# A change to a kernel

A Trainium2 kernel in raw Bass. Each change is traced through the code before it is run; then its result is given, and at the end why.

## The inputs

From the reference program:

~~~python
D_MODEL = 1024
BATCH = 1
SEQ = 256
DEPTH = 2
D_FF = 2816
RWKV_HEADS = 8
RWKV_HEAD_DIM = 64
RWKV_WIDTH = RWKV_HEADS * RWKV_HEAD_DIM
RWKV_DECAY_RANK = 32
RWKV_A_RANK = 32
RWKV_GATE_RANK = 96
MLSTM_HEADS = 4
MLSTM_HEAD_DIM = 128
MLSTM_WIDTH = MLSTM_HEADS * MLSTM_HEAD_DIM
MLSTM_CONV = 4
MLSTM_CHUNK = 128
RWKV_COLS = 3 * RWKV_WIDTH + RWKV_DECAY_RANK + RWKV_A_RANK + RWKV_GATE_RANK
MLSTM_COLS = 4 * MLSTM_WIDTH + 2 * MLSTM_HEADS
GATE_COLS = 2 * D_MODEL
N_IN = RWKV_COLS + MLSTM_COLS + GATE_COLS
RMS_EPS = 1e-6
RWKV_GN_EPS = 64e-5
MLSTM_NORM_EPS = 1e-5
L2_EPS = 1e-12
kernel_name = 'hybrid_rwkv7_mlstm_macaron_adaln'
~~~

The reference program's inputs, by name, type and shape:

~~~text
x: float32 [1, 256, 1024]
c: float32 [1, 1024]
ada_w: float32 [2, 1024, 9216]
ada_b: float32 [2, 9216]
norm_g: float32 [2, 3, 1024]
ffn_w_in: float32 [2, 2, 1024, 5632]
ffn_w_out: float32 [2, 2, 2816, 1024]
mix_w_in: float32 [2, 1024, 5800]
rwkv_mu: float32 [2, 1696]
rwkv_w0: float32 [2, 512]
rwkv_w_up: float32 [2, 32, 512]
rwkv_a0: float32 [2, 512]
rwkv_a_up: float32 [2, 32, 512]
rwkv_g_up: float32 [2, 96, 512]
rwkv_k_k: float32 [2, 512]
rwkv_k_a: float32 [2, 512]
rwkv_r_k: float32 [2, 8, 64]
rwkv_ln_g: float32 [2, 512]
rwkv_ln_b: float32 [2, 512]
mlstm_conv_w: float32 [2, 4, 1024]
mlstm_conv_b: float32 [2, 1024]
mlstm_gate_b: float32 [2, 8]
mlstm_ln_g: float32 [2, 512]
branch_w_rwkv: float32 [2, 512, 1024]
branch_w_mlstm: float32 [2, 512, 1024]
mix_w_out: float32 [2, 1024, 1024]
final_g: float32 [1024]
~~~

## The kernel

This version passes the check below. Parts that the changes do not touch are left out, as marked.

~~~python
from contextlib import ExitStack
import numpy as np
import concourse.bass as bass
from concourse import mybir
F32 = mybir.dt.float32
ALU = mybir.AluOpType
ACT = mybir.ActivationFunctionType
AXX = mybir.AxisListType.X
P = 128
D = 1024
KT = D // P
T = 256
# ... lines 13 to 15 left out
NC = FF // P
# ... lines 17 to 19 left out
SLOT = 3 * D
# ... lines 21 to 46 left out
N_PROJ = len(PROJ)
U_GATES = NC + N_PROJ
# ... lines 49 to 57 left out
    last, places, held, had = [-1] * RING_CELLS, [], [], []
# ... lines 59 to 81 left out
def pair_before(label, buffers):
    i, at = PAIR_NAMES.index(label), 2 if buffers else 1
    return next((PAIR_NAMES[n] for n in reversed(range(i)) if PAIRS[n][at] == PAIRS[i][at]), None)
# ... lines 85 to 98 stand in the diff
UNITS = 4
def ada_blocks(l, half):
    if half == 0:
# ... lines 102 to 121 left out
    before, done = 0.0, []
# ... lines 123 to 145 left out
    def step(self, label=None, layer=None):
        self.count += 1
        if label is not None:
            key = (self.layer if layer is None else layer, label)
            assert key not in self.labels, key
            self.labels[key] = self.count
        return self.sem, 1
    def close(self):
        self.numbers[self.name] = self.labels
    def at(self, l, label):
        if self.known is None:
            return self.sem, 1
        return self.sem, self.known[(l, label)]
    def last(self, l=None):
        return self.sem, self.count
def trunk(nc, numbers, x_in, c_in, ada_w, ada_b, norm_g, ffn_w_in, ffn_w_out, mix_w_in, rwkv_mu, rwkv_w0,
          rwkv_w_up, rwkv_a0, rwkv_a_up, rwkv_g_up, rwkv_k_k, rwkv_k_a, rwkv_r_k, rwkv_ln_g, rwkv_ln_b,
          conv_w, conv_b, gate_b, mlstm_ln_g, branch_r, branch_m, w_out, final_g, out):
    with ExitStack() as ctx:
# ... lines 165 to 168 left out
        def view(flat, *shape):
            names = "abcd"[:len(shape)]
            return flat.rearrange("p (" + " ".join(names) + ") -> p " + " ".join(names),
                                  **dict(zip(names, shape)))
        x = sb("x", [P, KT, T])
        xn = sb("xn", [P, TT, D])
        hT = sb("hT", [P, KT, T])
        ring = sb("ring", [P, RING_CELLS * 1024])
        ada_stage = sb("ada_stage", [P, 2, 4, BLOCK])
        ada_acc = sb("ada_acc", [P, 2, BLOCK])
        ada_turn = sb("ada_turn", [P, BLOCK])
# ... lines 180 to 220 left out
        arena = sb("arena", [P, 16128])
        taken = [0]
        t_sums = view(y_both[:, :, :].rearrange("p a b -> p (a b)"), 4, 4, P)
        def carve(*shape):
            size = int(np.prod(shape))
            flat = arena[:, taken[0]:taken[0] + size]
# ... lines 227 to 282 left out
        ada_first = view(arena[:, 2048:2048 + 6 * 4 * BLOCK], 6, 4, BLOCK)
        out_sums = view(arena[:, 6144:6144 + 3 * 2048], 3, 4, 4, P)
        merged_sums = view(arena[:, 3072:5120], 4, 4, P)
        final_diag = view(raw[:, :, :].rearrange("p a b -> p (a b)")[:, 0:D], KT, P)
# ... lines 287 to 293 stand in the diff
        y_tmp = layer_sets[0][0][2]
        branch_gates = view(ada_stage[:, :, :, :].rearrange("p a b c -> p (a b c)"), KT, 2, T)
        merged = view(xn[:, :, :].rearrange("p a b -> p (a b)"), KT, T)
        yn_r = xn[:, :, 0:512]
        yn_m = xn[:, :, 512:1024]
        ps = ctx.enter_context(nc.psum_tensor("ps", [P, 8, 512], F32))
        def quad(b):
            return view(ps[:, b, :], 4, P)
        def duo(b):
            return view(ps[:, b, :], 2, T)
        slot_full = [sem(f"slot_full{s}") for s in range(FULLS)]
        slot_free = sem("slot_free")
# ... lines 306 to 325 left out
        PE = Steps("pe_done", numbers, sem("pe_done"))
        DV = Steps("dve_done", numbers, sem("dve_done"))
        AC = Steps("act_done", numbers, sem("act_done"))
        PO = Steps("pool_done", numbers, sem("pool_done"))
        def slot(l, use, size=SLOT):
            at = 1024 * RING[l * USES + use][0]
            return ring[:, at:at + size]
# ... lines 333 to 336 left out
        def landed(l, use):
            u = l * USES + use
            return full_of(l, use), 16 * sum(FILL[n % USES] for n in range(u % FULLS, u + 1, FULLS))
        def tile_weights(l, place):
            b, at = place
            return view(slot(l, NC + b, 8 * WIDE[b]), 8, WIDE[b])[:, :, at:at + P]
        def pair_weights(l, label):
            _, _, _, top, bottom = PAIRS[PAIR_NAMES.index(label)]
            if bottom is None:
# ... lines 346 to 351 stand in the diff
            if label == "gates 1":
                return in_parts, in_parts[:, 3, :]
# ... lines 354 to 379 left out
        def _(sp):
            waited = [0]
            def room(l, use):
                u, before = l * USES + use, RING[l * USES + use][1]
                if before >= 0:
                    sp.wait_ge(slot_free, before + 1)
# ... lines 386 to 412 left out
            for l in range(DEPTH):
# ... lines 414 to 423 left out
                for ct in range(KT):
                    use = U_GATES + ct
                    room(l, use)
                    for n, col in enumerate((C_GR, C_GM)):
                        sp.dma_start(view(slot(l, use, 2048), 2, 8, P)[:, n],
                                     win[:, :, col + ct * P:col + ct * P + P]).then_inc(full_of(l, use), 16)
# ... lines 430 to 452 left out
        def _(po):
# ... lines 454 to 485 left out
            po.tensor_tensor(view(quarters_of[:, :], NH, 32), ident[:, 64:68].unsqueeze(2).broadcast_to([P, NH, 32]),
                             ident[:, 96:100].unsqueeze(2).broadcast_to([P, NH, 32]), ALU.add).then_inc(*PO.step())
# ... lines 488 to 517 left out
            for l in range(DEPTH):
                for half in range(2):
                    if half:
                        po.wait_ge(*PE.at(l, "num"))
                        po.memset(xf[32:64, :, 0:32], 0.0).then_inc(*PO.step())
                        po.memset(xf[96:128, :, 0:32], 0.0).then_inc(*PO.step(f"xf {l}"))
                    for n, (layer, col) in enumerate(ada_blocks(l, half)):
                        for h in range(UNITS):
                            v = ADA_BEFORE[l, half] * UNITS + n * UNITS + h
                            po.wait_ge(ada_done, 4 * (v + 1) if v < 2 else 16 + 2 * (v - 1))
                            if v == 0:
                                po.wait_ge(*landed(0, up_use(0, 1)))
# ... lines 530 to 534 left out
        def _(ac):
            def act(out_, in_, func, label=None, **kw):
                nc.scalar.activation(out_, in_, func, **kw).then_inc(*AC.step(label))
# ... lines 538 to 559 left out
            def ffn(l, half, before):
                nc.scalar.preload_act_table(ACT.Silu)
                for s in range(STEPS):
# ... lines 563 to 586 left out
                    nc.scalar.activation(part[:, 0, :], ps[:, bank_x, 0:256], ACT.Copy).then_inc(x_copied, 1)
# ... lines 588 to 590 left out
                    nc.scalar.activation(part[:, 1, :], ps[:, bank_x, 0:256], ACT.Copy).then_inc(x_copied, 1)
                    ac.wait_ge(z_products, 2 * i + 1)
                    nc.scalar.activation(part[:, 2, :], ps[:, bank_z, 0:256], ACT.Copy).then_inc(z_copied, 1)
                    ac.wait_ge(x_products, 3 * i + 3)
                    nc.scalar.activation(part[:, 3, :], ps[:, bank_x, 0:256], ACT.Copy).then_inc(x_copied, 1)
# ... lines 596 to 645 left out
            for l in range(DEPTH):
# ... lines 647 to 652 left out
                def raw_tiles(first, bank, label):
                    ac.wait_ge(*PE.at(l, label))
                    act(raw[:, first:first + 2, 1:T + 1], duo(bank), ACT.Copy, label)
                def conv_tiles(first, bank, label):
                    ac.wait_ge(*PE.at(l, label))
                    act(conv_in[:, first:first + 2, 3:T + 3], duo(bank), ACT.Copy, label)
                def first_of(label):
                    bank = PAIRS[PAIR_NAMES.index(label)][1]
                    ac.wait_ge(*PE.at(l, f"{label} bank"))
# ... lines 662 to 673 stand in the diff
                    for n, (dst, rows) in enumerate(((sw, RB_W0), (aa, RB_A0))):
                        for q in range(2):
                            p = 2 * g + q
                            act(dst[:, q, :], duo(6 + n)[:, q, :], ACT.Sigmoid, f"sigmoids {g}" if n and q else None,
# ... lines 678 to 743 left out
                for b in range(2):
                    ac.wait_ge(*PE.at(l, f"state {b}"))
                    act(c_aug[:, 2 * b:2 * b + 2, :], duo(4 + b)[:, :, 0:129], ACT.Copy, f"state {b}")
                ac.wait_ge(*PE.at(l, "o 1"))
                act(sig_o[:, 2:4, :], duo(1), ACT.Sigmoid, "o 1")
                first_of("gates 0")
                ac.wait_ge(*DV.at(l, "m variance"))
# ... lines 751 to 759 stand in the diff
                    act(dst[:, :, 0:64], view(ps[:, 0, :], 8, 64), ACT.Copy)
                    act(dst[64:128, :, 64:128], view(ps[0:64, 1, :], 8, 64), ACT.Copy)
                    act(dst[0:64, :, 64:128], view(ps[64:128, 1, :], 8, 64), ACT.Copy, f"turned {name}")
                def copied(label, bank):
                    ac.wait_ge(*PE.at(l, label))
                    act(px[:, 0], view(ps[:, bank, :], 16, 32), ACT.Copy, label)
                def power(label):
                    ac.wait_ge(*PE.at(l, label))
                    for g in range(2):
# ... lines 769 to 791 stand in the diff
                    act(az[:, 8 * g:8 * g + 8, 0:64], view(ps[:, g, :], 8, 64), ACT.Copy, "turned a" if g else None)
                ac.wait_ge(*PE.at(l, "xo"))
                act(xf[0:32, :, 32:64], view(ps[0:32, 2, :], 16, 32), ACT.Copy, "xo")
                for h in range(2):
# ... lines 796 to 815 stand in the diff
                        ac.wait_ge(*DV.at(l, f"out parts {p - 1}"))
                    act(out_parts[:, 7, :], ps[:, 2 * p, 0:P], ACT.Copy, f"out first {p}")
# ... lines 818 to 840 left out
        def _(dv):
            V = nc.vector
            def link(l, ins, label=None):
                ins.then_inc(*DV.step(label))
                dv.wait_ge(*DV.last(l))
            def free(ins, label=None):
                ins.then_inc(*DV.step(label))
# ... lines 848 to 962 left out
            def ffn_down(l, half):
                t_sums_of(l, half, 1)
                for p in range(PAIRS_FF - 2):
                    dv.wait_ge(*PE.at(l, f"sums read {half} {p}"))
# ... lines 967 to 996 left out
            def residual(l, half, name):
# ... lines 998 to 1016 left out
                dv.wait_ge(*PE.at(l, f"sums read {half} {PAIRS_FF - 1}"))
# ... lines 1018 to 1023 left out
            def token_sums(l, name):
                dv.wait_ge(*PO.at(None, "constants"))
                x11, x12, x21, x22 = (hT[:, k:k + 4, t:t + P] for k in (0, 4) for t in (0, P))
                t1, t2, t3, t4 = (t_sums[:, n] for n in range(4))
                for k in (0, 1, 2, 4, 6):
                    dv.wait_ge(*AC.at(l, f"hT {name} {k}"))
                dv.wait_ge(*DV.at(l, f"hT {name} 7"))
                done = t_sums_done(l, name)
                V.tensor_tensor(t1, x12, x11, ALU.subtract).then_inc(t_summed, 1)
                V.tensor_tensor(t3, x22, x12, ALU.subtract).then_inc(t_summed, 1)
                dv.wait_ge(t_summed, done - 3)
                V.tensor_tensor(t2, x22, t1, ALU.subtract).then_inc(t_summed, 1)
                dv.wait_ge(t_summed, done - 1)
                V.tensor_tensor(t4, x21, t2, ALU.subtract).then_inc(t_summed, 1)
            def weight_sums(l, half, p, late):
# ... lines 1039 to 1042 left out
                a11, a12, a21, a22 = (w[:, k:k + 4, g, :] for g in range(2) for k in (0, 4))
                s1, s2, s3, s4 = (w_sums[:, p % 2, n] for n in range(4))
                if not late:
                    dv.wait_ge(*landed(l, up_use(half, p)))
                    V.tensor_tensor(s1, a21, a22, ALU.add).then_inc(w_summed, 1)
                    V.tensor_tensor(s3, a11, a21, ALU.subtract).then_inc(w_summed, 1)
                    return
                dv.wait_ge(w_summed, done + 1)
                V.tensor_tensor(s2, s1, a11, ALU.subtract).then_inc(w_summed, 1)
                dv.wait_ge(w_summed, done + 3)
                V.tensor_tensor(s4, a12, s2, ALU.subtract).then_inc(w_summed, 1)
            def down_sums(l, half, p):
                done = 4 * SUMS_BEFORE[l, half, "down", p]
                w = down_weights(l, half, p)
                a11, a21, a12, a22 = (w[:, c, d] for c in range(2) for d in range(2))
                s1, s2, s3, s4 = (d_sums[:, p % 2, n] for n in range(4))
                dv.wait_ge(*landed(l, down_use(half, p)))
                V.tensor_tensor(s1, a21, a22, ALU.add).then_inc(w_summed, 1)
                V.tensor_tensor(s3, a11, a21, ALU.subtract).then_inc(w_summed, 1)
                dv.wait_ge(w_summed, done + 1)
                V.tensor_tensor(s2, s1, a11, ALU.subtract).then_inc(w_summed, 1)
                dv.wait_ge(w_summed, done + 3)
                V.tensor_tensor(s4, a12, s2, ALU.subtract).then_inc(w_summed, 1)
            def t_sums_of(l, half, batch):
# ... lines 1067 to 1069 left out
                if batch == 2:
                    dv.wait_ge(slot_free, l * USES + down_use(half, 2) + 1)
# ... lines 1072 to 1074 left out
                t1, t2, t3, t4 = (dst[:, :, n, :] for n in range(4))
                done = t_hid_done(l, half, first)
                V.tensor_tensor(t1, b12, b11, ALU.subtract).then_inc(h_summed, 1)
                V.tensor_tensor(t3, b22, b12, ALU.subtract).then_inc(h_summed, 1)
                dv.wait_ge(h_summed, done - 3)
                V.tensor_tensor(t2, b22, t1, ALU.subtract).then_inc(h_summed, 1)
                dv.wait_ge(h_summed, done - 1)
                V.tensor_tensor(t4, b21, t2, ALU.subtract).then_inc(h_summed, 1)
# ... lines 1083 to 1163 left out
            for l in range(DEPTH):
# ... lines 1165 to 1180 left out
                sets = layer_sets[l]
                def shift(cur, prev, mu, dst, label, scratch):
                    link(l, V.tensor_tensor(scratch, prev, cur, ALU.subtract))
# ... lines 1184 to 1190 stand in the diff
                    free(V.tensor_tensor(t1, x12, x11, ALU.subtract), "in t1")
                    free(V.tensor_tensor(t3, x22, x12, ALU.subtract))
                    dv.wait_ge(*DV.at(l, "in t1"))
                    link(l, V.tensor_tensor(t2, x22, t1, ALU.subtract))
                    free(V.tensor_tensor(t4, x21, t2, ALU.subtract), "in t sums")
                def pair(label, dst):
                    bank = PAIRS[PAIR_NAMES.index(label)][1]
                    sums, first = parts_of(label)
                    both = view(ps[:, bank:bank + 2, :].rearrange("p a b -> p (a b)"), 8, P)
# ... lines 1200 to 1210 left out
                def pair_sums(label):
# ... lines 1212 to 1214 left out
                    for use in pair_uses(label):
                        dv.wait_ge(*landed(l, use))
                    a, b = pair_weights(l, label)
                    a11, a12, a21, a22 = a[:, 0:4, :], a[:, 4:8, :], b[:, 0:4, :], b[:, 4:8, :]
                    s1, s2, s3, s4 = (in_sums[:, buffer, n] for n in range(4))
                    dv.wait_ge(*DV.last(l))
                    free(V.tensor_tensor(s1, a21, a22, ALU.add), f"s1 {label}")
                    free(V.tensor_tensor(s3, a11, a21, ALU.subtract))
# ... lines 1223 to 1228 stand in the diff
                    if label is not None:
                        dv.wait_ge(*AC.at(l, label))
                    for i in (first, first + 1):
# ... lines 1232 to 1249 left out
                def prep_first(g):
# ... lines 1251 to 1253 left out
                    if g:
                        dv.wait_ge(slot_free, HELD_BEFORE[l] + 1)
# ... lines 1256 to 1365 left out
                dv.wait_ge(*PE.at(l, "num"))
                num = ps[:, 4:8, :].rearrange("p a (b c) -> p (a b) c", b=2)
# ... lines 1368 to 1373 left out
                for c in range(2):
                    free(V.tensor_tensor(ym4[:, c], num[:, 4 * c:4 * c + 4, 0:128],
                                         stat[:, 2, 4 * c:4 * c + 4].unsqueeze(2).broadcast_to([P, 4, P]),
                                         ALU.mult), "num read" if c else None)
# ... lines 1378 to 1385 stand in the diff
                        dv.wait_ge(*AC.at(l, "o 1"))
                    free(V.scalar_tensor_tensor(y_m[:, h, :], duo(4 + h // 2)[:, h % 2, :],
# ... lines 1388 to 1397 left out
                def flat(a):
# ... lines 1399 to 1414 left out
                def masked_mk(g):
                    dv.wait_ge(*PE.at(l, f"kr {g}"))
                    for h in range(2):
                        free(V.tensor_tensor(mk[:, 8 * g + h:8 * g + 8:2, :], view(ps[:, 4 + h, :], 4, P),
                                             mask_t[:, 1:3, :].rearrange("p m n -> p (m n)").unsqueeze(1)
                                             .broadcast_to([P, 4, P]), ALU.mult), f"kr {g}" if h else None)
                dv.wait_ge(*PE.at(l, "n"))
                masked(px[:, 0], "n16", 0)
                dv.wait_ge(*DV.last(l))
                flipped("nt16", pt, px[:, 0])
# ... lines 1425 to 1451 stand in the diff
                                         mask_t[:, 0, :].unsqueeze(1).broadcast_to([P, 8, 64]), ALU.mult),
                         "mrb" if h else None)
# ... lines 1454 to 1459 stand in the diff
                free(V.tensor_tensor(by_chunk(gt_s), ps[:, 2:4, 0:256].rearrange("p c (q n) -> p c q n", q=4),
                                     by_chunk(diag), ALU.add), "gt")
                dv.wait_ge(*PE.at(l, "qt"))
                for g in range(2):
                    free(V.tensor_tensor(qt[:, 4 * g:4 * g + 4].rearrange("p e (c n) -> p c e n", c=2),
# ... lines 1465 to 1476 stand in the diff
                link(l, V.tensor_copy(y_q[:, :, :, 1], view(ps[:, 5, :], 2, 4, 64)), "y")
                y_heads = yn_r.rearrange("p a (b c) -> p a b c", b=8)
# ... lines 1479 to 1490 left out
                t1, t2, t3, t4 = (merged_sums[:, n] for n in range(4))
                def out_weight_sums(p):
                    use = U_OUT + p
                    w = view(slot(l, use, 2048), 8, 2, P)
                    a11, a12, a21, a22 = (w[:, k:k + 4, g, :] for g in range(2) for k in (0, 4))
                    s1, s2, s3, s4 = (out_sums[:, p, n] for n in range(4))
                    dv.wait_ge(*landed(l, use))
                    free(V.tensor_tensor(s1, a21, a22, ALU.add), f"out s1 {p}")
                    free(V.tensor_tensor(s3, a11, a21, ALU.subtract), f"out s3 {p}")
                    dv.wait_ge(*DV.at(l, f"out s1 {p}"))
# ... lines 1501 to 1523 left out
                for p in range(3):
                    both = view(ps[:, 2 * p:2 * p + 2, :].rearrange("p a b -> p (a b)"), 8, P)
# ... lines 1526 to 1563 left out
        def _(pe):
            def mm(out_, lhsT, rhs, start=True, stop=True, **kw):
                return nc.tensor.matmul(out_, lhsT, rhs, start=start, stop=stop, **kw)
# ... lines 1567 to 1575 left out
            def ahead(l, name, w0, w1, w2):
                pe.wait_ge(*DV.at(l, f"factors {name}"))
                for n, w in enumerate((w0, w1, w2)):
                    for k in range(KT):
# ... lines 1580 to 1588 left out
                        if n == k == 0:
                            last.then_inc(slot_free, 1)
                return last
            def hT_ready(l, name, k):
                pe.wait_ge(*(AC if k in (0, 1, 2, 4, 6) else DV).at(l, f"hT {name} {k}"))
# ... lines 1594 to 1605 left out
            def ffn(l, half, name, before):
                n0 = steps_before(l, half)
                owed = [False]
                def used(ins, k):
                    if k == 0 and owed[0]:
                        ins.then_inc(slot_free, 1)
                        owed[0] = False
                def up(s):
                    w = up_weights(l, half, 0)
                    if s == 0:
                        pe.wait_ge(*landed(l, up_use(half, 0)))
# ... lines 1617 to 1628 left out
                def up_pair(p):
                    w = up_weights(l, half, p)
                    x11, x12, x21, x22 = (lambda j, k=k, t=t: hT[:, k + j, t:t + P] for k in (0, 4) for t in (0, P))
                    a11, a12, a21, a22 = (w[:, k:k + 4, g, :] for g in range(2) for k in (0, 4))
                    t1, t2, t3, t4 = (lambda j, n=n: t_sums[:, n, j, :] for n in range(4))
                    s1, s2, s3, s4 = (w_sums[:, p % 2, n] for n in range(4))
                    summed, i = 4 * SUMS_BEFORE[l, half, "up", p], pairs_before(l, half, p)
                    bank_x, bank_w, bank_z = up_banks(p)
                    pe.wait_ge(*landed(l, up_use(half, p)))
# ... lines 1638 to 1646 left out
                    product(bank_x, a11, x11, first=True).then_inc(x_products, 1)
# ... lines 1648 to 1651 left out
                    product(bank_x, s2, t2).then_inc(x_products, 1)
                    product(bank_z, s1, t1, first=True).then_inc(z_products, 1)
                    pe.wait_ge(x_copied, 3 * i + 2)
                    product(bank_x, s3, t3).then_inc(x_products, 1)
                    pe.wait_ge(w_summed, summed + 4)
                    pe.wait_ge(z_copied, i + 1)
                    product(bank_z, s4, x22, final=True).then_inc(z_products, 1)
                    pe.wait_ge(x_copied, 3 * i + 3)
                    product(bank_x, a22, t4, final=True).then_inc(gu_ready, 1)
# ... lines 1661 to 1673 left out
                def down_product(number, p):
                    w = down_weights(l, half, p)
                    a11, a21, a12, a22 = (w[:, c, d] for c in range(2) for d in range(2))
                    b11, b12, b21, b22 = (hidT[:, 2 * p + c, t:t + P] for c in range(2) for t in (0, P))
                    s1, s2, s3, s4 = (d_sums[:, p % 2, n] for n in range(4))
                    t1, t2, t3, t4 = (t_hid[p][:, n, :] for n in range(4))
                    bank, a, b, sums = {1: (0, a11, b11, 0), 6: (1, s2, t2, 3), 7: (2, s3, t3, 2), 5: (3, s1, t1, 1),
                                        2: (4, a12, b21, 0), 3: (5, s4, b22, 4), 4: (6, a22, t4, 0)}[number]
                    if number == 1:
                        pe.wait_ge(*landed(l, down_use(half, p)))
                        pe.wait_ge(h_summed, t_hid_done(l, half, p))
                    if sums:
                        pe.wait_ge(w_summed, 4 * SUMS_BEFORE[l, half, "down", p] + sums)
# ... lines 1687 to 1690 left out
                    if sums == 4:
                        last.then_inc(*PE.step(f"sums read {half} {p}"))
                    if p == PAIRS_FF - 1 and sums != 4:
                        last.then_inc(*PE.step(f"P{number} {half}"))
                    elif number == 4:
                        last.then_inc(slot_free, 1)
# ... lines 1697 to 1770 left out
            for l in range(DEPTH):
# ... lines 1772 to 1774 left out
                owed = [False]
                def block_of(b):
                    use = NC + b
                    pe.wait_ge(*landed(l, use))
                    return view(slot(l, use, 8 * WIDE[b]), 8, WIDE[b])
                def product(out_, w, cols, tokens=None, after=False):
                    for k in range(KT):
# ... lines 1782 to 1787 left out
                        if k == 0 and owed[0]:
                            last.then_inc(slot_free, 1)
# ... lines 1790 to 1795 left out
                def pair(label, begin=True, end=True):
                    _, bank, buffer, _, _ = PAIRS[PAIR_NAMES.index(label)]
                    for use in pair_uses(label):
                        pe.wait_ge(*landed(l, use))
                    a, b = pair_weights(l, label)
                    both = view(ps[:, bank:bank + 2, :].rearrange("p a b -> p (a b)"), 8, P)
                    def halves(w, k):
                        return lambda j: w[:, k + j, :]
                    def one(place, w, x_):
                        for j in range(4):
                            last = mm(both[:, place, :], w(j), x_(j), start=(j == 0), stop=(j == 3))
                            if j == 0 and owed[0]:
                                last.then_inc(slot_free, 1)
# ... lines 1809 to 1815 stand in the diff
                            pe.wait_ge(*DV.at(l, pair_before(label, False)))
                        one(0, halves(a, 0), x11)
                        one(1, halves(a, 4), x21)
                        pe.wait_ge(*DV.at(l, "in t sums"))
                        one(3, halves(b, 4), t4)
                        pe.wait_ge(*DV.at(l, f"sums {label}"))
                        one(2, s3, t3).then_inc(*PE.step(f"{label} bank"))
                    if not end:
                        return
                    one(4, s2, t2)
# ... lines 1826 to 1845 stand in the diff
                    for q in range(2):
                        p = 2 * g + q
                        for n, rows in enumerate((slice(0, 32), slice(32, 64))):
                            last = mm(duo(6 + n)[:, q, :], up_wa[rows, p * P:p * P + P], low_wa[rows, :])
# ... lines 1850 to 1982 left out
                last.then_inc(*PE.step("num"))
# ... lines 1984 to 2181 left out
                last.then_inc(*PE.step("y"))
                pe.wait_ge(*AC.at(l, "low g"))
                for b in range(2):
# ... lines 2185 to 2191 stand in the diff
                            last = turn(duo(2 + b)[:, p % 2, t * P:t * P + P], yn_r[:, t, p * P:p * P + P])
                    last.then_inc(*PE.step(f"y turned {b}"))
                def branch(n, j, y, label):
                    use = U_BRANCH + 2 * n + j // 2
                    if j % 2 == 0:
                        pe.wait_ge(*landed(l, use))
                    w = view(slot(l, use, 2048), 4, 512)
                    for i in range(2):
                        at = (2 * j + i) % 4 * P
                        for k in range(4):
                            last = mm(duo(4 + j)[:, i, :], w[:, k, at:at + P], y[:, k, :], start=(k == 0),
                                      stop=(k == 3))
                            if i == k == 0 and owed[0]:
                                last.then_inc(slot_free, 1)
                                owed[0] = False
                    last.then_inc(*PE.step(f"{label} {j}"))
# ... lines 2208 to 2215 stand in the diff
                        y_turned(0)
                        y_turned(1)
                pe.wait_ge(*DV.at(l, "y_r"))
# ... lines 2219 to 2221 left out
                def out_pair(p):
                    w = view(slot(l, U_OUT + p, 2048), 8, 2, P)
                    both = view(ps[:, 2 * p:2 * p + 2, :].rearrange("p a b -> p (a b)"), 8, P)
                    a11, a12, a21, a22 = (w[:, k:k + 4, g, :] for g in range(2) for k in (0, 4))
                    return both, a11, a12, a22, *(out_sums[:, p, n] for n in range(4))
                def seventh(out_, a, b, label=None):
                    for k in range(4):
                        last = mm(out_, a[:, k, :], b[:, k, :], start=(k == 0), stop=(k == 3))
                        if k == 0 and owed[0]:
                            last.then_inc(slot_free, 1)
# ... lines 2232 to 2235 left out
                t1, t2, t3, t4 = (merged_sums[:, n] for n in range(4))
                pe.wait_ge(*DV.at(l, "merge 1"))
                for p in range(3):
                    both, a11, a12, a22, s1, s2, s3, s4 = out_pair(p)
                    pe.wait_ge(*landed(l, U_OUT + p))
                    seventh(both[:, 0, :], a11, m11)
                pe.wait_ge(*DV.at(l, "out t1"))
                for p in range(2):
                    both, a11, a12, a22, s1, s2, s3, s4 = out_pair(p)
                    pe.wait_ge(*DV.at(l, f"out s1 {p}"))
                    seventh(both[:, 5, :], s1, t1)
                pe.wait_ge(*DV.at(l, "merge 3"))
                for p in range(3):
                    both, a11, a12, a22, s1, s2, s3, s4 = out_pair(p)
                    seventh(both[:, 1, :], a12, m21)
                    pe.wait_ge(*DV.at(l, "out t3"))
                    pe.wait_ge(*DV.at(l, f"out s3 {p}"))
                    seventh(both[:, 2, :], s3, t3)
                    pe.wait_ge(*DV.at(l, "out t4"))
                    seventh(both[:, 3, :], a22, t4, f"out bank {p}")
                    if p == 2:
                        pe.wait_ge(*DV.at(l, "out s1 2"))
                        seventh(both[:, 5, :], s1, t1)
                    pe.wait_ge(*DV.at(l, "out t2"))
                    pe.wait_ge(*DV.at(l, f"out s2 {p}"))
                    seventh(both[:, 4, :], s2, t2)
                    pe.wait_ge(*DV.at(l, f"out s4 {p}"))
# ... lines 2263 to 2265 left out
                pe.wait_ge(*landed(l, U_OUT + 3))
                for i in range(2):
                    for k in range(KT):
                        last = mm(duo(6)[:, i, :], w[:, k, i * P:i * P + P], merged[:, k, :], start=(k == 0),
                                  stop=(k == KT - 1))
                        if k == 0 and owed[0]:
                            last.then_inc(slot_free, 1)
# ... lines 2273 to 2311 left out
~~~

## The check

Each version is built for the chip and then run in the instruction-level simulator with its race detector on. The run must end, and the outputs must be finite and agree with the reference within bounds. A version can fail by a data race, a semaphore race, a deadlock, NaN or inf, wrong values, a read of memory that it has not written, or a refusal by the build. The simulator fills memory that was never written with NaN and refuses most reads of bytes that still belong to an earlier tile. The race detector takes semaphore waits and drains, with what follows from them, as order. Queue order serves between TensorE's matmuls and transposes, except in the row-tile case below; on another engine it does not order a compute instruction's write after an earlier compute instruction's read, whatever the distance. It also counts as data races, when nothing orders them, two engines on one PSUM bank and 32-partition quadrant, reads included; two matmuls from different row tiles of one tiling mode into one bank and quadrant; and two Pool instructions in which different Q7 cores both read or both write the same 16 partitions, the cores being counted from each operand's start partition. A wait on an engine's compute instruction covers its earlier compute instructions. Most reads of SBUF or PSUM bytes last written under another tensor's name are refused, padding included.

## Change 1, to the kernel above

~~~diff
--- before.py
+++ after.py
@@ -85,14 +85,13 @@
 def pair_uses(label):
     _, _, _, top, bottom = PAIRS[PAIR_NAMES.index(label)]
     return [U_GATES + top] if bottom is None else [NC + b for b in sorted({top[0], bottom[0]})]
-GATE_PLACES = (("num", 5), ("n", 8), ("a", 8), ("b", 8), ("c", 8), ("d", 8), ("e", 8), ("f", 9), ("h", 7),
-               ("i", 4), ("j", 5), ("k", 5), ("tail", 13))
-GATE_BANK = (2, 3, 6, 7, 6, 7, 6, 7)
-def gate_steps(place):
-    first = 32
-    for name, n in GATE_PLACES:
+SEVENTHS = (("num", 4), ("n", 3), ("a", 4), ("b", 3), ("c", 4), ("d", 3), ("e", 4), ("f", 3), ("h", 4), ("i", 3),
+            ("j", 4), ("k", 3))
+def gate_sevenths(place):
+    first = 0
+    for name, n in SEVENTHS:
         if name == place:
-            return range(first, first + n)
+            return [(2 + s // 7, s % 7) for s in range(first, first + n)]
         first += n
 BLOCK = 512
 WIDE_BLOCK = 1024
@@ -287,7 +286,7 @@
         scaled = view(arena[:, 0:KT * (T + 1)], KT, T + 1)
         quarters = view(xn[:, :, :].rearrange("p a b -> p (a b)"), 2, 4, 2, P)
         in_sums = view(ada_stage[:, :, :, :].rearrange("p a b c -> p (a b c)"), 2, 4, 4, P)
-        in_t_sums = view(arena[:, 3072:5120], 4, 4, P)
+        in_t_sums = [view(flat, 4, P) for flat in (ada_acc[:, 0, :], ada_acc[:, 1, :], ada_turn[:, :], arena[:, 15616:16128])]
         in_parts = view(xn[:, 1, 0:5 * P], 5, P)
         gate_parts = view(xn[:, 0, 0:4 * P], 4, P)
         shift_tmp = view(xn[:, 0, 0:512], 2, T)
@@ -346,6 +345,10 @@
                 w = view(slot(l, U_GATES + top, 2048), 2, 8, P)
                 return w[:, 0], w[:, 1]
             return tile_weights(l, top), tile_weights(l, bottom)
+        def gate_blocks(l, ct):
+            flat = slot(l, U_GATES + ct)
+            w, more = view(flat[:, 0:2048], 2, 2, 4, P), view(flat[:, 2048:3072], 2, 4, P)
+            return w[:, 0, 0], w[:, 0, 1], w[:, 1, 0], w[:, 1, 1], more[:, 0], more[:, 1]
         def parts_of(label):
             if label == "gates 0":
                 return gate_parts, gate_parts[:, 3, :]
@@ -662,12 +665,12 @@
                     if pair_before(label, False) is not None:
                         ac.wait_ge(*DV.at(l, pair_before(label, False)))
                     act(parts_of(label)[1], ps[:, bank, 0:P], ACT.Copy, f"{label} first")
-                def gates(place):
-                    for s in gate_steps(place):
-                        if s % 16 == 15:
-                            ct = s // 16
-                            ac.wait_ge(*PE.at(l, f"gates {ct}"))
-                            act(branch_gates[:, ct], duo(GATE_BANK[ct]), ACT.Sigmoid, f"gates {ct}")
+                def gate_first(ct):
+                    ac.wait_ge(*PE.at(l, f"gates {ct} bank"))
+                    act(gate_parts[:, 3, :], ps[:, 6, 0:P], ACT.Copy, f"gates {ct} first")
+                def gate_sigmoid(ct):
+                    ac.wait_ge(*DV.at(l, f"gates {ct}"))
+                    act(branch_gates[:, ct], branch_gates[:, ct], ACT.Sigmoid, f"gates {ct}")
                 def sigmoids(g):
                     ac.wait_ge(*PE.at(l, f"up w {g}"))
                     ac.wait_ge(*PE.at(l, f"up {g}"))
@@ -751,9 +754,8 @@
                 act(stat[:, 1, 0:8], stat[:, 1, 0:8], ACT.Sqrt, "m deviation", scale=1.0 / P, bias=eps[:, 2:3])
                 first_of("gates 1")
                 for ct in range(2):
-                    ac.wait_ge(*DV.at(l, f"gates {ct}"))
-                    act(branch_gates[:, ct], branch_gates[:, ct], ACT.Sigmoid, f"gates {ct}")
-                gates("num")
+                    gate_sigmoid(ct)
+                gate_first(2)
                 def turned(name):
                     ac.wait_ge(*PE.at(l, f"turned {name}"))
                     dst = {"v": v_tm, "b": b_tm, "k": k_tm}[name].rearrange("p q t c -> p (q t) c")
@@ -769,23 +771,22 @@
                         if g:
                             ac.wait_ge(*DV.at(l, f"{label} 1"))
                         act(px[:, 0, 8 * g:8 * g + 8], view(ps[:, 2 + g, :], 8, 64)[:, :, 0:32], ACT.Copy, f"{label} {g}")
-                gates("n")
                 ac.wait_ge(*DV.at(l, "x 1"))
                 copied("p2", 2)
                 ac.wait_ge(*DV.at(l, "o32"))
                 act(o64.rearrange("p (e h) n -> p h e n", h=2),
                     ps[:, 0:2, :].rearrange("p h (e n) -> p h e n", n=64)[:, :, :, 0:32], ACT.Copy, "o64")
-                gates("a")
+                gate_sigmoid(2)
+                gate_first(3)
                 power("px 4")
                 turned("v")
-                gates("b")
                 power("px 8")
-                gates("c")
-                gates("d")
+                gate_sigmoid(3)
+                gate_first(4)
                 copied("g32", 3)
-                gates("e")
+                gate_sigmoid(4)
+                gate_first(5)
                 turned("b")
-                gates("f")
                 copied("g64", 3)
                 for g in range(2):
                     ac.wait_ge(*PE.at(l, "turned a"))
@@ -796,20 +797,20 @@
                     ac.wait_ge(*PE.at(l, "z0"))
                     act(az[:, h::2, 64:128], view(ps[:, 4 + h, :], 8, 64), ACT.Copy, "z0" if h else None)
                 turned("k")
-                gates("h")
+                gate_sigmoid(5)
+                gate_first(6)
                 for n, bank in ((0, 3), (1, 2)):
                     ac.wait_ge(*PE.at(l, f"uz {n}"))
                     act(uz[:, 8 * n:8 * n + 8:2, :], quad(bank), ACT.Copy, f"uz {n}")
-                gates("i")
                 ac.wait_ge(*PE.at(l, "h"))
                 h_c = h_s.rearrange("p (q c) n -> p c q n", q=4)
                 act(h_c[:, 0::2], view(ps[:, 0, :], 2, 4, 64), ACT.Copy)
                 act(h_c[:, 1], view(ps[:, 1, 0:256], 4, 64), ACT.Copy, "h")
-                gates("j")
-                gates("k")
+                gate_sigmoid(6)
+                gate_first(7)
+                gate_sigmoid(7)
                 ac.wait_ge(*DV.at(l, "r variance"))
                 act(stat[:, 1, 0:16], stat[:, 1, 0:16], ACT.Sqrt, "r deviation", scale=1.0 / 64, bias=eps[:, 1:2])
-                gates("tail")
                 for p in range(3):
                     ac.wait_ge(*PE.at(l, f"out bank {p}"))
                     if p:
@@ -1184,7 +1185,7 @@
                     link(l, V.scalar_tensor_tensor(dst, scratch, mu, cur, ALU.mult, ALU.add), label)
                 def in_token_sums():
                     x11, x12, x21, x22 = (hT[:, k:k + 4, t:t + P] for k in (0, 4) for t in (0, P))
-                    t1, t2, t3, t4 = (in_t_sums[:, n] for n in range(4))
+                    t1, t2, t3, t4 = in_t_sums
                     for k in (0, 1, 2, 4, 6):
                         dv.wait_ge(*AC.at(l, f"hT half 0 {k}"))
                     dv.wait_ge(*DV.at(l, "hT half 0 7"))
@@ -1223,6 +1224,36 @@
                     dv.wait_ge(*DV.at(l, f"s1 {label}"))
                     link(l, V.tensor_tensor(s2, s1, a11, ALU.subtract))
                     free(V.tensor_tensor(s4, a12, s2, ALU.subtract), f"sums {label}")
+                def gate_sums_first(ct):
+                    a11, a12, a21, a22, s1, s2 = gate_blocks(l, ct)
+                    dv.wait_ge(*landed(l, U_GATES + ct))
+                    free(V.tensor_tensor(s1, a21, a22, ALU.add), f"s1 gates {ct}")
+                    dv.wait_ge(*DV.at(l, f"s1 gates {ct}"))
+                    free(V.tensor_tensor(a21, a11, a21, ALU.subtract), f"s3 gates {ct}")
+                def gate_sums_second(ct):
+                    a11, a12, a21, a22, s1, s2 = gate_blocks(l, ct)
+                    dv.wait_ge(*DV.at(l, f"s1 gates {ct}"))
+                    free(V.tensor_tensor(s2, s1, a11, ALU.subtract), f"s2 gates {ct}")
+                def gate_sums_last(ct):
+                    a11, a12, a21, a22, s1, s2 = gate_blocks(l, ct)
+                    dv.wait_ge(*DV.at(l, f"s2 gates {ct}"))
+                    dv.wait_ge(*PE.at(l, f"gates {ct} a12"))
+                    free(V.tensor_tensor(a12, a12, s2, ALU.subtract), f"s4 gates {ct}")
+                def gate_pair(ct):
+                    both = view(ps[:, 6:8, :].rearrange("p a b -> p (a b)"), 8, P)
+                    sums, first = gate_parts, gate_parts[:, 3, :]
+                    a, b = branch_gates[:, ct, 0, :], branch_gates[:, ct, 1, :]
+                    dv.wait_ge(*PE.at(l, f"gates {ct} s1"))
+                    dv.wait_ge(*AC.at(l, f"gates {ct} first"))
+                    dv.wait_ge(*DV.last(l))
+                    link(l, V.tensor_tensor(sums[:, 0, :], first, both[:, 4, :], ALU.add))
+                    free(V.tensor_tensor(a[:, 0:P], first, both[:, 1, :], ALU.add))
+                    link(l, V.tensor_tensor(sums[:, 1:3, :], sums[:, 0:1, :].broadcast_to([P, 2, P]),
+                                            both[:, 2:6:3, :], ALU.add))
+                    free(V.tensor_tensor(b[:, 0:P], sums[:, 1, :], both[:, 3, :], ALU.add), f"gates {ct} bank read")
+                    free(V.tensor_tensor(b[:, P:T], sums[:, 1, :], both[:, 5, :], ALU.add))
+                    dv.wait_ge(*PE.at(l, f"gates {ct}"))
+                    free(V.tensor_tensor(a[:, P:T], sums[:, 2, :], both[:, 6, :], ALU.add), f"gates {ct}")
                 def conv_pair(label, first):
                     pair(label, lambda i: conv_in[:, first + i, 3:T + 3])
                 def shifted(first, label=None):
@@ -1378,8 +1409,12 @@
                 dv.wait_ge(*DV.last(l))
                 head_sums(l, ym4, 8, P, view(qk_flat[:, 0:1024], 2, 4, P), "m")
                 head_scaled(l, ym4, 8, P, "m")
+                gate_sums_first(2)
+                gate_sums_second(2)
                 for ct in range(2):
                     pair(f"gates {ct}", lambda i, ct=ct: branch_gates[:, ct, i, :])
+                gate_sums_last(2)
+                gate_sums_first(3)
                 for h in range(NH):
                     dv.wait_ge(*PE.at(l, f"y_m {h // 2}"))
                     if h == 0:
@@ -1425,27 +1460,43 @@
                 free(V.tensor_tensor(px[:, 1], px[:, 0], spread[:, :].unsqueeze(1).broadcast_to([P, 16, 32]), ALU.add),
                      "x 1")
                 masked(o32, "o32", 1)
+                gate_pair(2)
                 dv.wait_ge(*AC.at(l, "p2"))
                 flipped("p2t", pt, px[:, 0])
+                gate_sums_second(3)
+                gate_sums_last(3)
+                gate_sums_first(4)
                 power("px 4")
+                gate_sums_second(4)
+                gate_pair(3)
                 power("px 8")
+                gate_sums_last(4)
+                gate_sums_first(5)
                 grow("x 8", px[:, 1])
                 dv.wait_ge(*DV.last(l))
                 flipped("x16", xt, px[:, 1])
+                gate_sums_second(5)
+                gate_pair(4)
                 masked_mk(0)
+                gate_sums_last(5)
+                gate_sums_first(6)
                 grow("x 32", xt)
                 dv.wait_ge(*DV.last(l))
                 flipped("x64", pt, xt)
+                gate_sums_second(6)
+                gate_pair(5)
+                masked_mk(1)
                 for r in range(4):
                     rows, at = slice(32 * r, 32 * r + 32), 32 * (r % 2)
                     free(V.tensor_copy(xf[rows, :, at:at + 32], xt[rows, :, :]))
-                masked_mk(1)
                 dv.wait_ge(*PE.at(l, "xo"))
                 free(V.tensor_copy(xf[64:96, :, 32:64], view(ps[64:96, 2, :], 16, 32)), "xf")
                 free(V.tensor_tensor(view(diag.rearrange("p a b -> p (a b)"), 4, 2, 64),
                                      ident2[:, :].unsqueeze(1).unsqueeze(1).broadcast_to([P, 4, 2, 64]),
                                      view(pend[:, :, :].rearrange("p g c -> p (g c)"), 4, 4)[:, :, 1:3].unsqueeze(3)
                                      .broadcast_to([P, 4, 2, 64]), ALU.mult))
+                gate_sums_last(6)
+                gate_sums_first(7)
                 dv.wait_ge(*PE.at(l, "mrb"))
                 for h in range(2):
                     free(V.tensor_tensor(mrb[:, h::2, :], view(ps[:, 4 + h, :], 8, 64),
@@ -1454,6 +1505,8 @@
                 for n, bank in ((0, 1), (1, 0)):
                     dv.wait_ge(*PE.at(l, f"uz {n}"))
                     free(V.tensor_copy(uz[:, 8 * n + 1:8 * n + 8:2, :], quad(bank)), f"uz {n}")
+                gate_sums_second(7)
+                gate_pair(6)
                 def by_chunk(a):
                     return a.rearrange("p (q c) n -> p c q n", q=4)
                 dv.wait_ge(*PE.at(l, "gt"))
@@ -1465,12 +1518,15 @@
                                          ps[:, 4:6, 256 * g:256 * g + 256].rearrange("p c (e n) -> p c e n", n=64),
                                          sets[g][0][:, :, :, 1, :].rearrange("p q t (c n) -> p c (q t) n", c=2),
                                          ALU.add), "qt" if g else None)
+                gate_sums_last(7)
                 dv.wait_ge(*AC.at(l, "h"))
                 h3, s2 = h_s.rearrange("p (q c) n -> p q c n", q=4), s_s.rearrange("p (q c) n -> p q c n", q=4)
                 for c in (1, 2):
                     dv.wait_ge(*PE.at(l, f"chain {c}"))
                     free(V.tensor_tensor(s2[:, :, c - 1, :], view(ps[:, 2, 256 * (c - 1):256 * c], 4, 64),
                                          h3[:, :, c, :], ALU.add), f"chain {c}")
+                gate_pair(7)
+                dv.wait_ge(*DV.last(l))
                 dv.wait_ge(*PE.at(l, "y"))
                 y_q = yn_r.rearrange("p t (q h n) -> p t q h n", q=4, h=2)
                 free(V.tensor_copy(y_q[:, :, :, 0], view(ps[:, 4, :], 2, 4, 64)))
@@ -1809,7 +1865,7 @@
                                 owed[0] = False
                         return last
                     x11, x12, x21, x22 = (lambda j, k=k, t=t: hT[:, k + j, t:t + P] for k in (0, 4) for t in (0, P))
-                    t1, t2, t3, t4 = (lambda j, n=n: in_t_sums[:, n, j, :] for n in range(4))
+                    t1, t2, t3, t4 = (lambda j, t=t: t[:, j, :] for t in in_t_sums)
                     s1, s2, s3, s4 = (lambda j, n=n: in_sums[:, buffer, n, j, :] for n in range(4))
                     if begin:
                         if pair_before(label, False) is not None:
@@ -1826,20 +1882,37 @@
                     one(5, s1, t1)
                     one(6, s4, x22).then_inc(*PE.step(label))
                 def gates(place):
-                    for s in gate_steps(place):
-                        ct, half, k = s // 16, s // 8 % 2, s % 8
-                        use = U_GATES + ct
-                        if s % 16 == 0:
-                            pe.wait_ge(*landed(l, use))
-                            pe.wait_ge(*(AC.at(l, f"gates {ct - 2}") if ct >= 4 else
-                                         DV.at(l, "num read")))
-                        w = view(slot(l, use, 2048), 2, 8, P)[:, half]
-                        last = mm(duo(GATE_BANK[ct])[:, half, :], w[:, k, :], hT[:, k, :], start=(k == 0),
-                                  stop=(k == KT - 1))
-                        if owed[0]:
-                            last.then_inc(slot_free, 1)
-                            owed[0] = False
-                        if s % 16 == 15:
+                    x11, x12, x21, x22 = (lambda j, k=k, t=t: hT[:, k + j, t:t + P] for k in (0, 4) for t in (0, P))
+                    t1, t2, t3, t4 = (lambda j, t=t: t[:, j, :] for t in in_t_sums)
+                    both = view(ps[:, 6:8, :].rearrange("p a b -> p (a b)"), 8, P)
+                    for ct, n in gate_sevenths(place):
+                        a11, s4, s3, a22, s1, s2 = gate_blocks(l, ct)
+                        a12 = s4
+                        if n == 0:
+                            pe.wait_ge(*landed(l, U_GATES + ct))
+                            pe.wait_ge(*DV.at(l, f"gates {ct - 1} bank read" if ct > 2 else "num read"))
+                        elif n == 3:
+                            pe.wait_ge(*DV.at(l, f"s3 gates {ct}"))
+                        elif n == 4:
+                            pe.wait_ge(*DV.at(l, f"s2 gates {ct}"))
+                            if ct > 2:
+                                pe.wait_ge(*DV.at(l, f"gates {ct - 1}"))
+                        elif n == 6:
+                            pe.wait_ge(*DV.at(l, f"s4 gates {ct}"))
+                        at, w, x_ = ((0, a11, x11), (1, a12, x21), (3, a22, t4), (2, s3, t3), (4, s2, t2), (5, s1, t1),
+                                     (6, s4, x22))[n]
+                        for j in range(4):
+                            last = mm(both[:, at, :], w[:, j, :], x_(j), start=(j == 0), stop=(j == 3))
+                            if j == 0 and owed[0]:
+                                last.then_inc(slot_free, 1)
+                                owed[0] = False
+                        if n == 1:
+                            last.then_inc(*PE.step(f"gates {ct} a12"))
+                        elif n == 3:
+                            last.then_inc(*PE.step(f"gates {ct} bank"))
+                        elif n == 5:
+                            last.then_inc(*PE.step(f"gates {ct} s1"))
+                        elif n == 6:
                             last.then_inc(*PE.step(f"gates {ct}"))
                             owed[0] = True
                 def r_up(g):
@@ -2185,7 +2258,6 @@
                     for p in (2 * b, 2 * b + 1):
                         last = mm(duo(b)[:, p % 2, :], up_g[:, p * P:p * P + P], low_g[:, :])
                     last.then_inc(*PE.step(f"g {b}"))
-                gates("tail")
                 def y_turned(b):
                     for p in (2 * b, 2 * b + 1):
                         for t in range(TT):
@@ -2208,8 +2280,8 @@
                     owed[0] = j % 2 == 1
                 pe.wait_ge(*DV.at(l, "y"))
                 for j in range(4):
-                    if j >= 2:
-                        pe.wait_ge(*AC.at(l, f"gates {4 + j}"))
+                    if j == 2:
+                        pe.wait_ge(*DV.at(l, "gates 7"))
                     branch(0, j, y_m, "branch m")
                     if j == 1:
                         pe.wait_ge(*DV.at(l, "r normed"))
~~~

### Trace

1. Hunks in order.
- The old 16-step schedule (`GATE_PLACES`, `GATE_BANK`) becomes `SEVENTHS`: seven products per gate tile, ct 2 to 7.
- `in_t_sums` moves from arena[3072:5120] to `ada_acc`, `ada_turn` and arena[15616:16128].
- `gate_blocks` names six blocks of 512 in a ring slot, the last two at 2048:3072.
- ScalarE: `gates(place)` becomes `gate_first` (bank 6 into `gate_parts`) and `gate_sigmoid` (in place on `branch_gates`). Its later hunks re-place these calls.
- VectorE: `in_token_sums` takes the new buffers; `gate_sums_first/second/last` and `gate_pair` are new and interleaved with the inverse chain.
- TensorE: `pair` reads the new sums; `gates` issues sevenths into banks 6 and 7; `gates("tail")` goes; the branch wait becomes DV "gates 7".

2. Schedule count. 4+3+4+3+4+3+4+3+4+3+4+3 = 42 = 6 × 7. Place "num" gives ct 2, n 0 to 3; "n" gives ct 2, n 4 to 6; "a" gives ct 3, n 0 to 3; "b" gives ct 3, n 4 to 6; the last, "k", gives ct 7, n 4 to 6. The removed "tail" had 13 of the old steps, so nothing is lost with that call.

3. Is the algebra right? `view(flat[:, 0:2048], 2, 2, 4, P)` gives output half, then k half, as in `pair`: a11, a12, a21, a22. Products: place 0 a11·x11, 1 a12·x21, 3 a22·t4, 2 s3·t3, 4 s2·t2, 5 s1·t1, 6 s4·x22. With U2 = P0+P4, `both[:, 2:6:3, :]` picks places 2 and 5. Then a[0:P] = P0+P1; b[0:P] = U2+P2+P3; b[P:T] = U2+P2+P5; a[P:T] = U2+P5+P6. The sign of t4 = x21 − t2 makes place 3 an addition. The values are right.

4. In-place sums. `tensor_tensor(a21, a11, a21, subtract)` overwrites a21 after `dv.wait_ge(*DV.at(l, f"s1 gates {ct}"))`, so the earlier read is complete. `a12` is overwritten after "gates {ct} a12", the completion of n = 1, its only TensorE reader. n = 3, 4 and 6 wait for s3, s2 and s4; s1 precedes s2. Closed. Whether the third cell (2048:3072) belongs to the gate use depends on ring lines left out; no finding rests on it.

5. Moved token sums. t1 to t4 are 512 each, and 15616+512 = 16128 fits the arena. TensorE's first use waits "in t sums", after t4; t2 was linked before it. Other users of `ada_acc`, `ada_turn` and the arena tail stand in omitted lines, so their order cannot be checked here.

6. Is `gate_parts` reused too early? ScalarE writes part 3 for ct+1 after `gate_sigmoid(ct)`, whose wait is DV "gates {ct}". The last reader of part 3, `a[:, 0:P]`, is an earlier VectorE instruction. VectorE writes part 0 after `DV.last`, and parts 1:3 after a link. `gate_parts` also lies inside `yn_r`; the added `dv.wait_ge(*DV.last(l))` after `gate_pair(7)` stands before the `y_q` copies. Closed.

7. `branch_gates` shares `ada_stage` with `in_sums`. The VectorE write of tile ct follows PE "gates {ct} s1", later on TensorE than the pairs for gates 0 and 1 that read `in_sums`. TensorE completes matmuls in order, so those reads are over. Closed.

8. Bank 6 holds places 0 to 3. n = 3 increments "gates {ct} bank"; ScalarE waits for it and copies `ps[:, 6, 0:P]`. VectorE waits AC "gates {ct} first" before its own bank 6 reads. TensorE's next bank 6 write, n = 0 of ct+1, waits DV "gates {ct} bank read", on the read of place 3, and earlier reads are covered. In between the gate products write only bank 7. Bank 6 closes.

9. Bank 7 holds places 4, 5 and 6. Across tiles n = 4 waits DV "gates {ct-1}", so the previous reads are over. Within a tile, what separates VectorE's reads from n = 6? n = 5 carries `PE.step(f"gates {ct} s1")`; n = 6 carries `PE.step(f"gates {ct}")`. VectorE does:
`dv.wait_ge(*PE.at(l, f"gates {ct} s1"))`
then `sums[:, 0, :] = first + both[:, 4, :]`, then reads places 2 and 5, then `both[:, 5, :]`, and only then `dv.wait_ge(*PE.at(l, f"gates {ct}"))`.
So places 4 and 5 are read with completion known only up to n = 5. n = 6 writes place 6, `both[:, 6, :]`: bank 7, columns 256 to 383, all four quadrants. Disjoint columns do not help: the Trainium skill's PSUM page keys the collision on bank × quadrant, with TensorE writing while VectorE reads.

10. Does n = 6 wait for those reads? Its wait is `DV.at(l, f"s4 gates {ct}")`, from `gate_sums_last(ct)`. Trip ct = 3: VectorE issues sums_second(3), sums_last(3), sums_first(4), power("px 4"), sums_second(4), gate_pair(3). s4 precedes gate_pair(3), so n = 6 is released before the reads. n = 4 to 6 always share one place, so no foreign wait stands between n = 5 and n = 6.

11. Could an earlier VectorE wait on a later TensorE step already cover n = 6? For ct = 2 such a wait might come with "x 1" or "o32"; the TensorE placement of gates("n") is omitted. For ct = 3 the last foreign waits before gate_pair(3) come with power("px 4"). The removed ScalarE order was gates("a"), power("px 4"), turned("v"), gates("b"), power("px 8"). If TensorE keeps it, n = 4 to 6 of ct = 3 follow px 4 and precede px 8, and nothing VectorE waited for reaches n = 6. The AC wait "gates 3 first" reaches only n = 3. Trip ct = 4: place "d" stood between px 8 and g32, while gate_pair(4) follows grow("x 8") and a flip; cover there is uncertain. Trip ct = 7: gate_pair(7) follows PE "chain 2", which may cover "k". One uncovered trip suffices, and the printed gate waits do not order any of them.

12. Deadlock? gate_pair(2) needs n = 5 of ct 2, which needs s2 and s3 of tile 2, issued before pair("gates 0"), and gate_first(2), which needs n = 3. gate_sums_last(3) needs n = 1 of ct 3, which needs "gates 2 bank read", issued earlier. gate_first(3) follows gate_sigmoid(2), which needs gate_pair(2). No cycle appears. The branch wait on DV "gates 7" covers gate_pair(7)'s reads of banks 6 and 7 before branch writes them, from j = 2 on.

13. Weighing. Values, in-place sums and bank 6 hold. The unproved places are the third ring cell and the new homes of the token sums; either could also show as a race. The fault met first on the printed lines is bank 7: VectorE reads places 4 and 5 after "gates {ct} s1" while TensorE may write place 6, its s4 wait being met earlier. The forecast is a data race by PSUM bank conflict, most clearly at ct = 3 in layer 0.

Verdict before the run: it fails with a data race (chance of passing: 14 in 100).

### Result

The version failed with a data race.

~~~text
PsumBankConflict: PSUM bank conflict (core 0): DVE READ(ps) and the earlier PE WRITE(ps) both use PSUM bank 7, partitions 0-31, and nothing orders them: the earlier instruction is PE instruction #1466 and engine DVE is only synchronized with PE instructions through #1462.
Prior Instruction I-7192 :  PE Matmult out=[dt.float32@ps_set+3840:[[4096, 128], [1, 128]]] in=[dt.float32@hT_set+1920:[[2048, 128], [1, 128]], dt.float32@ring_set+3968:[[12288, 128], [1, 128]]] start_tensor_calc=False stop_tensor_calc=True tile_size=(128, 128) tile_position=(0, 0)  update:S[pe_done]++1
Current Instruction I-2851 : DVE TensorTensor wait:S[dve_done]>=349 out=[dt.float32@xn_set:[[2048, 128], [1, 128]]] in=[dt.float32@xn_set+384:[[2048, 128], [1, 128]], dt.float32@ps_set+3584:[[4096, 128], [1, 128]]] op=AluOpType.add  update:S[dve_done]++1
~~~

## Trying a fix

Step 9 found it: VectorE reads `ps+3584`, place 4 of bank 7, synchronized through #1462, the end of n = 5. The write at `ps+3840` is place 6, ending n = 6 four matmuls later at #1466. VectorE must first wait for "gates {ct}".

~~~diff
--- before.py
+++ after.py
@@ -1244,5 +1244,5 @@
                     sums, first = gate_parts, gate_parts[:, 3, :]
                     a, b = branch_gates[:, ct, 0, :], branch_gates[:, ct, 1, :]
-                    dv.wait_ge(*PE.at(l, f"gates {ct} s1"))
+                    dv.wait_ge(*PE.at(l, f"gates {ct}"))
                     dv.wait_ge(*AC.at(l, f"gates {ct} first"))
                     dv.wait_ge(*DV.last(l))
~~~

Every `gate_pair` read of bank 7 now follows n = 6, and the next bank 7 write already waits DV "gates {ct-1}". No cycle is added: `gate_sums_last(ct)` precedes `gate_pair(ct)` for all six tiles, and n = 4 to 6 share one place. The later wait becomes redundant. The third ring cell and the new homes of the token sums may still hide a fault, since their other users are left out; passing is more likely than not. Chance of passing: 69 in 100.

The patched version passed the check.

The run confirms that waiting for `f"gates {ct}"` before any `gate_pair` read clears the check; the patched version was not run on a chip. It cures the fault. It gives up the overlap of n = 6 with VectorE's earlier reads, those of bank 6 included. The later wait and the "s1" increment at n = 5 are now redundant. No other printed place shows the same slip.

## Why change 1 failed

The check's bank rule decides the case, and the Trainium skill's PSUM page states it too: two engines must not be in one bank and quadrant unordered, whichever columns they touch. Before the change, ScalarE read a tile of ct 2 to 7 only after PE "gates {ct}", its last step, and TensorE reused a bank only after "num read" or AC "gates {ct-2}".

By the skill page a run on a chip goes wrong when the accesses overlap: it ends with status 1004 and colliding reads mostly return wrong data.

The trace in hindsight. The forecast was right. Step 9 decided it, with step 10 showing that the s4 wait is met too early. Step 11 and the "most clearly at ct = 3 in layer 0" of step 13 rested on left-out TensorE placement and the old ScalarE order; the message does not name the tile or layer. Steps 4 and 5 left the third ring cell and the new homes of the token sums open. The patched version keeps both, so the check finds no fault there.

To carry over. When a consumer's wait is split so that it reads part of a PSUM bank before the producer's last matmul there, check that each remaining matmul into the same bank and quadrant, whatever its columns, either waits for the reads or is complete before them.
